# A change to a kernel

A Trainium2 kernel in raw Bass. Each change is traced through the code before it is run; then its result is given, and at the end why.

## The inputs

From the reference program:

~~~python
D_MODEL = 1024
BATCH = 1
SEQ = 1024
DEPTH = 1
GRID_W = 64
CTX_LEN = 256
N_HEADS = 8
N_KV_HEADS = 2
HEAD_DIM = 64
GROUP = N_HEADS // N_KV_HEADS
ATTN_W = N_HEADS * HEAD_DIM
KV_W = N_KV_HEADS * HEAD_DIM
WINDOW = 128
BLOCK = 128
HYENA_W = D_MODEL // 2
HYENA_ORDER = 2
FILTER_BANDS = 16
FILTER_EMB = 1 + 2 * FILTER_BANDS
FILTER_HIDDEN = 64
DECAY_TARGET = 1e-2
FAST_DECAY_PCT = 0.3
SLOW_DECAY_PCT = 1.5
ROPE_BASE = 10000.0
AXIS_ROT = HEAD_DIM // 2
N_EXPERTS = 16
EC_CAPACITY = 2
D_FF = 2048
N_BRANCHES = 2
EPS = 1e-6
NEG = -1e30
OFF_Q = 3 * HYENA_W
OFF_K = OFF_Q + ATTN_W
OFF_V = OFF_K + KV_W
OFF_G = OFF_V + KV_W
IN_W = OFF_G + N_BRANCHES * D_MODEL
kernel_name = 'hybrid_hyena_swa_ec_dit_layer'
~~~

The reference program's inputs, by name, type and shape:

~~~text
x: float32 [1, 1024, 1024]
c: float32 [1, 1024]
ctx: float32 [1, 256, 1024]
c_ctx: float32 [1024]
ada_w: float32 [1, 1024, 6144]
ada_b: float32 [1, 6144]
norm1: float32 [1, 1024]
norm2: float32 [1, 1024]
w_in: float32 [1, 1024, 4352]
conv_w: float32 [1, 3, 1536]
conv_b: float32 [1, 1536]
filt_w1: float32 [1, 33, 64]
filt_b1: float32 [1, 64]
filt_w2: float32 [1, 64, 64]
filt_b2: float32 [1, 64]
filt_w3: float32 [1, 64, 64]
filt_b3: float32 [1, 64]
filt_freq: float32 [1, 64]
filt_out: float32 [1, 64, 2048]
hyena_bias: float32 [1, 2, 512]
q_norm: float32 [1, 64]
k_norm: float32 [1, 64]
attn_sink: float32 [1, 8]
w_branch_a: float32 [1, 512, 1024]
w_branch_b: float32 [1, 512, 1024]
w_out: float32 [1, 1024, 1024]
router: float32 [1, 1024, 16]
w_gate: float32 [1, 16, 1024, 2048]
w_up: float32 [1, 16, 1024, 2048]
w_down: float32 [1, 16, 2048, 1024]
~~~

## The kernel

This version passes the check below. Parts that the changes do not touch are left out, as marked.

~~~python
from contextlib import ExitStack
import numpy as np
import concourse.bass as bass
from concourse import mybir
P = 128
D = 1024
L = 1024
LC = 256
KD = D // P
NT = L // P
NTC = LC // P
NTA = NT + NTC
LA = L + LC
HY = 512
NCH = HY // P
HC = HY // 2
ORD = 2
LQ = L // 4
# ... lines 19 to 21 left out
HD = 64
# ... lines 23 to 26 left out
CAP = 2 * L // NE
# ... lines 28 to 30 left out
EMB = 1 + 2 * BANDS
FH = 64
# ... lines 33 to 37 left out
H2 = 2 * FH
NEG = -1e30
GRID_W = 64
NG = NH + NKV
GRP = NH // NKV
ROT = HD // 2
# ... lines 44 to 54 left out
G_UNITS = 2 * D // UW
UNITS = QKV_UNITS + HY_UNITS + G_UNITS
FH2 = FF // D
HU = 4
# ... lines 59 to 70 left out
def shape_constants():
    f = np.float32
    t = np.linspace(0.0, 1.0, L, dtype=f)[:, None]
    w = (f(2.0 * np.pi) * np.arange(L, dtype=f)[:, None] / f(L)).astype(f)
    fr = np.linspace(1e-4, BANDS - 1, BANDS, dtype=f)[None, :]
    feat = np.concatenate([t, np.cos((fr * w).astype(f)), -np.sin((fr * w).astype(f))], axis=-1).astype(f)
# ... lines 77 to 79 left out
    order = np.concatenate([np.arange(q, L, 4) for q in range(4)])
    row = np.repeat(np.arange(L // GRID_W, dtype=f), GRID_W)
    col = np.tile(np.arange(GRID_W, dtype=f), L // GRID_W)
    inv = (f(10000.0) ** (-np.arange(0, ROT, 2, dtype=f) / f(ROT))).astype(f)
    ang = np.concatenate([row[:, None] * inv, col[:, None] * inv], axis=-1).astype(f)
    fq = np.pi * (2 * np.arange(LQ)[None, :] + 1) / (2 * L)
# ... lines 86 to 93 left out
    return {
        "sel": sel.reshape(NH, -1),
        "feat": np.ascontiguousarray(feat[order].T),
        "decay": np.ascontiguousarray((decay[order] / f(L)).reshape(NT, P, HY).transpose(1, 0, 2).reshape(P, -1)),
# ... lines 98 to 102 left out
def build(nc, A, out):
    root = ExitStack()
    with root:
        taken = []
        def sem(name):
            taken.append(nc.alloc_semaphore(name=name))
            return taken[-1]
# ... lines 110 to 114 left out
            def sb(name, shape, dt=F32):
                return stack.enter_context(nc.sbuf_tensor(name, shape, dt))
# ... lines 117 to 120 left out
        sb, _ = scope(root)
        g["z_dram"] = nc.dram_tensor("z_dram", [OFF_Q, L], F32).ap()
        g["gate_dram"] = nc.dram_tensor("gate_dram", [2 * D, L], F32).ap()
        g["yb_dram"] = nc.dram_tensor("yb_dram", [NH * HD, L], F32).ap()
        g["mb_dram"] = nc.dram_tensor("mb_dram", [D, L // 2], F32).ap()
        g["xn2_dram"] = nc.dram_tensor("xn2_dram", [L, D], F32).ap()
        g["ident"] = sb("ident", [P, P])
        g["ones"] = sb("ones", [P, P])
        g["cols1"] = sb("cols1", [P, 80])
# ... lines 130 to 132 left out
        g["g1row"] = sb("g1row", [P, D])
        g["g2row"] = sb("g2row", [P, D])
        right, filters = ExitStack(), ExitStack()
        g["hid"] = right.enter_context(nc.sbuf_tensor("hid", [H2, L // 2], F32, side="right"))
        with ExitStack() as s12:
            sb12, _ = scope(s12)
            g["qkv"] = sb12("qkv", [P, NTA, QKV])
            g["sil"] = sb12("sil", [P, 2, KD])
            with ExitStack() as s:
                sbh, _ = scope(s)
                with ExitStack() as below:
                    g["ada"] = scope(below)[0]("ada", [P, 2 * D // 512, KD, 512])
# ... lines 145 to 147 left out
            g["tf"] = right.enter_context(nc.sbuf_tensor("dft_in", [P, 10, FC, LQ], F32, side="right"))
# ... lines 149 to 152 left out
        with ExitStack() as s:
            sby, _ = scope(s)
            with ExitStack() as below:
                sbw, _ = scope(below)
                g["wo_hi"], g["wo_lo"] = (sbw(n, [P, KD, D], F32R) for n in ("wo_hi", "wo_lo"))
            g["ya"] = sby("ya", [P, NCH, L])
            with ExitStack() as below:
                sbw, _ = scope(below)
                g["yb"], g["wa"], g["wb"] = (sbw(n, [P, NCH, D]) for n in ("yb_in", "w_a", "w_b"))
            hyena(g, right, filters)
            g["late"] = root.enter_context(nc.sbuf_tensor("late", [P, L], F32, side="right"))
            g["affT"] = g["late"][0:AFF, 0:L // 2]
            with ExitStack() as below:
                g["mT_hi"], g["mT_lo"] = (below.enter_context(nc.sbuf_tensor(n, [P, KD, L], F32R, side="right"))
                                          for n in ("mT_hi", "mT_lo"))
            g["ring"] = root.enter_context(nc.sbuf_tensor("ring", [P, RAW, 2048], F32, side="right"))
# ... lines 169 to 180 left out
def front(g):
    nc, sem, A = g["nc"], g["sem"], g["A"]
    ident, ones, cols1, cols2, mod = g["ident"], g["ones"], g["cols1"], g["cols2"], g["mod"]
    h_hi, h_lo, sil, qkv = g["h_hi"], g["h_lo"], g["sil"], g["qkv"]
    GROUPS = [(h, k) for h in range(3) for k in range(KD)]
    SECTIONS = 2 * D // 512
# ... lines 187 to 189 left out
    groups += [(2, t, None) for t in range(NTA)]
# ... lines 191 to 201 left out
    with ExitStack() as s:
        sb, ps = g["scope"](s)
        sig = sb("sig", [P, 2 * KD])
        ss, rt, r0, tt = (sb(n, [P, NTA]) for n in ("ss", "rt", "r0", "tt"))
        scale = sb("mod_scale", [P, KD, 2])
        ssq, root, rstd, tmp = (sb(n, [P, NTA, NG]) for n in ("ssq", "q_root", "rstd", "q_tmp"))
        w = sb("w_raw", [P, 2, KD, UW])
        w_hi, w_lo = [sb("w_hi0", [P, KD, UW], F32R)], [sb("w_lo0", [P, KD, UW], F32R)]
        with ExitStack() as below:
# ... lines 211 to 213 left out
            ub = sbb("ub", [P, L + 2])
            work = sbb("work", [P, 4 * NG * ROT])
            zs = sbb("zs", [P, 2, L])
            ada2 = sbb("ada_rest", [P, KD, UW])
            acc = sbb("ada_acc", [P, 2, UW])
            wrow = sbb("wrow", [P, NG, HD])
            cos, sin = sbb("cos", [P, NT, ROT]), sbb("sin", [P, NT, ROT])
            xn = sbb("xn", [P, NG, HD])
# ... lines 222 to 228 stand in the diff
        sq = work[:, 0:NG * HD]
        rope = [work[:, NG * ROT * i:NG * ROT * (i + 1)].rearrange("p (h d) -> p h d", d=ROT) for i in range(4)]
        spare = g["qkv"][:].rearrange("p t n -> p (t n)")
        feat, w1 = spare[0:EMB, 0:L], spare[0:EMB, L:L + 2 * H2].rearrange("e (a h) -> e a h", a=2)
        w2, w3 = (spare[0:H2, 6144 + H2 * i:6144 + H2 * i + H2] for i in range(2))
        vec = spare[0:H2, 6144 + 2 * H2:6144 + 2 * H2 + 4]
# ... lines 235 to 250 stand in the diff
        sig_ready, sil_ready = sem("sig_ready"), sem("sil_ready")
        section_done, section_copied, mod_t = sem("section_done"), sem("section_copied"), sem("mod_t")
        mod_ready = sem("mod_ready")
        ss_ready, root_ready, norm_step, xn_ready = sem("ss_ready"), sem("root_ready"), sem("norm_step"), sem("xn_ready")
        x_t, h_f, h_f_act, hi_ready, lo_ready = sem("x_t"), sem("h_f"), sem("h_f_act"), sem("h_hi_ready"), sem("h_lo_ready")
        def tokens(h):
            return (512 * h, 512) if h < 2 else (L, LC)
# ... lines 258 to 268 left out
        ADA = 4 * D // UW
# ... lines 270 to 274 left out
        with nc.Block() as block:
            @block.sync
            def _(sp):
                at = 0
                for name, n in (("ada_b", 48), ("norm1", 8), ("norm2", 8), ("c", 8)):
                    sp.dma_start(rows1[at:at + n, :], A[name].rearrange("o (j p) -> (o j) p", p=P)).then_inc(rows_in, 16)
                    at += n
                sp.dma_start(rows1[at:at + 8, :], A["c_ctx"].rearrange("(j p) -> j p", p=P)).then_inc(rows_in, 16)
# ... lines 283 to 303 stand in the diff
                    c = unit_column(u)
                    sp.dma_start(w[:, u % 2], A["w_in"][0][:, c:c + UW].rearrange("(k p) n -> p k n", p=P))\
                      .then_inc(w_in[u % 2], 16)
                load(0)
                load(1)
# ... lines 309 to 315 left out
                for u in range(UNITS):
                    if 3 <= u + 2 < UNITS:
                        load(u + 2)
                    for m in ada_parts(u):
                        if m:
                            sp.wait_ge(acc_ready, m)
                        c = 2 * D + UW * m
                        sp.dma_start(ada2[:], A["ada_w"][0][:, c:c + UW].rearrange("(k p) n -> p k n", p=P))\
# ... lines 324 to 332 left out
            def _(pool):
                pool.memset(ident[:], 0.0).then_inc(consts, 1)
                pool.memset(ones[:], 1.0).then_inc(consts, 1)
                pool.wait_ge(consts, 2)
                pool.affine_select(out=ident[:], in_=ident[:], compare_op=ALU.not_equal, fill=1.0, base=0,
                                   pattern=[[-1, P]], channel_multiplier=1).then_inc(consts, 1)
                pool.memset(spare[0:H2, L:L + 2 * H2], 0.0).then_inc(f_zero, 1)
                pool.memset(spare[0:H2, 6144:6144 + 2 * H2], 0.0).then_inc(f_zero, 1)
# ... lines 341 to 356 stand in the diff
                        act.wait_ge(group_done, last[u - 2])
                    act.activation(w_hi[u % 2][:], w[:, u % 2], ACT.Copy).then_inc(w_hi_ready, 1)
                def evacuate(i):
                    u, c, h = groups[i]
                    act.wait_ge(group_done, i + 1)
                    src = pz[:, bank(i), :]
                    if u < QKV_UNITS:
                        act.activation(qkv[:, c, UW * u:UW * u + UW], src[:, 0:UW], ACT.Copy).then_inc(evacuated, 1)
                    elif u < QKV_UNITS + HY_UNITS:
# ... lines 366 to 368 left out
                        act.activation(ub[:, 1 + 512 * h:513 + 512 * h], src, ACT.Copy).then_inc(evacuated, 1)
                    else:
# ... lines 371 to 375 left out
                        act.activation(gs[:, n % 2, 512 * h:512 * h + 512], src, ACT.Sigmoid).then_inc(evacuated, 1)
# ... lines 377 to 380 left out
                def sine(layer):
                    act.wait_ge(f_step, 6 * (layer + 1))
                    act.activation(hid[:], un, ACT.Sin).then_inc(sin_ready, 1)
                for t in range(NTA):
                    act.wait_ge(x_in[t // 2], 16)
# ... lines 386 to 398 stand in the diff
                for i, (h, k) in enumerate(GROUPS):
                    a, n = tokens(h)
                    if i % 2:
                        v = int(h == 2)
                        act.wait_ge(x_t, i + 1)
                        if i >= 3:
                            act.wait_ge(lo_ready, i - 2)
                        act.activation(hf[:, i % 3, :n], p_x[:, i % 3, :n], ACT.Identity, bias=mod[:, k, v:v + 1],
# ... lines 407 to 410 left out
                    act.activation(h_hi[:, k, a:a + n], hf[:, i % 3, :n], ACT.Copy).then_inc(hi_ready, 1)
# ... lines 412 to 434 left out
            def _(dve):
                dve.wait_ge(rows_t, 1)
                dve.tensor_copy(cols1[:], p_rows[:, 0:80]).then_inc(cols_ready, 1)
                dve.tensor_copy(cols2[:], p_rows[:, 80:136]).then_inc(cols_ready, 1)
                dve.wait_ge(sig_ready, 1)
                dve.wait_ge(cols_ready, 2)
                dve.tensor_tensor(sil[:].rearrange("p s k -> p (s k)"), cols1[:, 64:80], sig[:], ALU.mult)\
                   .then_inc(sil_ready, 1)
                def weights_low(u):
                    dve.wait_ge(w_hi_ready, u + 1)
                    dve.tensor_tensor(w_lo[u % 2][:], w[:, u % 2], w_hi[u % 2][:].bitcast(F32), ALU.subtract)\
                       .then_inc(w_lo_ready, 1)
                def filter_layer(layer):
                    at = 6 * layer
                    dve.wait_ge(fz_ready, layer + 1)
                    if layer:
                        dve.wait_ge(sin_ready, layer)
                    dve.tensor_scalar(un, p_f[:], vec[:, layer:layer + 1], vec[:, 3:4], ALU.add, ALU.mult)\
                       .then_inc(f_step, 1)
                    dve.wait_ge(f_step, at + 1)
                    dve.tensor_scalar(kn, un, 1.0 / TWO_PI, MAGIC, ALU.mult, ALU.add).then_inc(f_step, 1)
                    dve.wait_ge(f_step, at + 2)
                    dve.tensor_scalar(kn, kn, -MAGIC, None, ALU.add).then_inc(f_step, 1)
                    dve.wait_ge(f_step, at + 3)
                    dve.scalar_tensor_tensor(out=un, in0=kn, scalar=-PI_HI, in1=un, op0=ALU.mult, op1=ALU.add)\
                       .then_inc(f_step, 1)
                    dve.wait_ge(f_step, at + 4)
                    dve.scalar_tensor_tensor(out=un, in0=kn, scalar=-PI_LO, in1=un, op0=ALU.mult, op1=ALU.add)\
# ... lines 463 to 477 stand in the diff
                dve.wait_ge(mod_ready, 2)
                for v in range(2):
                    dve.scalar_tensor_tensor(out=scale[:, :, v], in0=mod[:, 8:16, v], scalar=1.0,
                                             in1=cols1[:, 48:56], op0=ALU.add, op1=ALU.mult).then_inc(mod_ready, 1)
                dve.wait_ge(mod_ready, 4)
                def modulate(i):
# ... lines 484 to 488 left out
                    dve.tensor_scalar(hf[:, i % 3, :n], p_x[:, i % 3, :n], scale[:, k, v:v + 1], mod[:, k, v:v + 1],
                                      ALU.mult, ALU.add).then_inc(h_f, 1)
                def low_part(i):
# ... lines 492 to 494 left out
                    dve.tensor_tensor(h_lo[:, k, a:a + n], hf[:, i % 3, :n], h_hi[:, k, a:a + n].bitcast(F32),
                                      ALU.subtract).then_inc(lo_ready, 1)
                for i in range(len(GROUPS)):
                    if i % 2 == 0:
# ... lines 499 to 504 stand in the diff
                        weights_low(1)
                low_part(len(GROUPS) - 1)
                def ada_part(m):
                    dve.wait_ge(ada2_in, 16 * (m + 1))
# ... lines 509 to 511 left out
                    dve.tensor_scalar(a, ada2[:, 0, :], sil[:, 0, 0:1], None, ALU.mult).then_inc(acc_step, 1)
                    for k in range(1, KD):
                        dve.wait_ge(acc_step, (KD - 1) * m + k)
                        dve.scalar_tensor_tensor(out=a, in0=ada2[:, k, :], scalar=sil[:, 0, k:k + 1], in1=a,
                                                 op0=ALU.mult, op1=ALU.add)\
                           .then_inc(acc_step if k < KD - 1 else acc_ready, 1)
                def head_squares(i):
                    a = 0 if i < NT else NH
                    w_ = (NG - a) * HD
                    src = qkv[:, i, HD * a:HD * NG]
                    if i:
                        dve.wait_ge(ssq_ready, i + 1)
                    dve.tensor_tensor(sq[:, 0:w_], src, src, ALU.mult).then_inc(sq_ready, 1)
# ... lines 525 to 528 left out
                def norm_heads(i):
# ... lines 530 to 550 left out
                    s_ = sin[:, i, :].unsqueeze(1).broadcast_to([P, NG, ROT])
                    even, odd = xn[:, :, 0:HD:2], xn[:, :, 1:HD:2]
                    for r, a, b in zip(rope, (even, odd, even, odd), (c, s_, s_, c)):
# ... lines 554 to 558 left out
                def gate_rows():
                    dve.wait_ge(sums_done, ADA)
                    dve.tensor_tensor(mod[:, 16:48, 0], p_mod[:, 0:32], cols1[:, 16:48], ALU.add).then_inc(mod2_ready, 1)
                    dve.wait_ge(mod2_ready, 1)
                    dve.scalar_tensor_tensor(out=g["A2"][:], in0=mod[:, 32:40, 0], scalar=1.0, in1=cols1[:, 56:64],
# ... lines 564 to 568 left out
                    for q in range(4):
# ... lines 570 to 572 left out
                        dve.tensor_tensor(diag[:, q % 2], ident[:].unsqueeze(1).broadcast_to([P, 4, P]),
# ... lines 574 to 581 left out
                for u in range(UNITS):
                    if 2 <= u + 1 < UNITS:
                        weights_low(u + 1)
# ... lines 585 to 589 left out
                    if u == QKV_UNITS:
                        dve.wait_ge(small_in, 16 * (NG + 2))
                        dve.wait_ge(evacuated, first[QKV_UNITS])
                        for i in range(NTA):
                            head_squares(i)
                        dve.wait_ge(ssq_ready, NTA + 1)
# ... lines 596 to 598 left out
                    if QKV_UNITS < u <= QKV_UNITS + NTA:
# ... lines 600 to 602 left out
                    for c in range(2):
# ... lines 604 to 612 left out
                        dve.tensor_scalar(t1, b[:, 1:L + 1], cols2[:, 12 + n:13 + n], cols2[:, 36 + n:37 + n],
                                          ALU.mult, ALU.add).then_inc(conv_step, 1)
                        dve.wait_ge(conv_step, 2 * n + 1)
                        dve.scalar_tensor_tensor(out=t1, in0=b[:, 0:L], scalar=cols2[:, n:n + 1], in1=t1,
                                                 op0=ALU.mult, op1=ALU.add).then_inc(conv_step, 1)
                        dve.wait_ge(conv_step, 2 * n + 2)
                        dve.scalar_tensor_tensor(out=zs[:, n % 2, :], in0=b[:, 2:L + 2], scalar=cols2[:, 24 + n:25 + n],
# ... lines 620 to 623 left out
            def _(pe):
                def column_sums(m):
                    pe.wait_ge(acc_ready, m + 1)
                    for c in range(2):
                        mm = pe.matmul(p_mod[:, 2 * m + c:2 * m + c + 1], acc[:, m % 2, P * c:P * c + P], ones[:, 0:1],
                                       start=True, stop=True)
                    mm.then_inc(sums_done, 1)
                def project(i):
# ... lines 632 to 641 left out
                    for k in range(KD):
                        if h is None:
                            mm = three(pe, pz[:, bank(i), 0:UW], h_hi[:, k, P * c:P * c + P], h_lo[:, k, P * c:P * c + P],
                                       hi[:, k, :], lo[:, k, :], k == 0, k == KD - 1)
                        else:
                            mm = three(pe, pz[:, bank(i), :], hi[:, k, P * c:P * c + P], lo[:, k, P * c:P * c + P],
# ... lines 648 to 657 left out
                            pe.wait_ge(g_copied, q)
                        pe.matmul(p_g[:], ones[:], diag[:, q % 2].rearrange("p k n -> p (k n)"), start=True, stop=True)\
                          .then_inc(g_done, 1)
                pe.wait_ge(consts, 3)
                pe.wait_ge(rows_in, 80)
# ... lines 663 to 689 stand in the diff
                        pe.matmul(p_f[:], w3, hid[:], start=True, stop=True).then_inc(fz_ready, 1)
                    if i >= 3:
                        pe.wait_ge(h_f_act if (i - 3) % 2 else h_f, (i - 3) // 2 + 1)
                    tiles = range(4 * h, min(4 * h + 4, NTA))
                    pe.wait_ge(xn_ready, tiles[-1] + 1)
                    for n, t in enumerate(tiles):
                        mm = pe.transpose(p_x[:, i % 3, P * n:P * n + P], x[:, t, P * k:P * k + P], ident[:])
# ... lines 697 to 713 left out
def attention(g):
    nc, sem, A = g["nc"], g["sem"], g["A"]
    ident, qkv = g["ident"], g["qkv"]
    U = NT * NH
    SC = HD ** -0.5
    with ExitStack() as s:
        sb, ps = g["scope"](s)
# ... lines 721 to 753 left out
        def rows(kv):
            return slice(HD * kv, HD * kv + HD)
# ... lines 756 to 762 left out
        with nc.Block() as block:
            @block.sync
            def _(sp):
# ... lines 766 to 768 left out
                for h in range(2):
                    sp.dma_start(fout[FH * h:FH * h + FH].rearrange("h a b c -> h (a b c)"), A["filt_out"][0])\
# ... lines 771 to 800 left out
            def _(act):
                def q_high(n, bank):
# ... lines 803 to 805 left out
                    for kv in range(NKV):
                        ins = act.activation(qS[rows(kv), n % 3, kv].rearrange("p j t -> p (j t)"), bank[rows(kv), :],
                                             ACT.Copy)
                    ins.then_inc(qk_hi, 1)
                def k_high(job, src):
                    a, b = KEYS[job]
                    act.wait_ge(qk_turned, job)
                    for kv in range(NKV):
                        ins = act.activation(kS[rows(kv), kv, a:b], src[rows(kv), 0:b - a], ACT.Copy)
                    ins.then_inc(qk_hi, 1)
                def k_beside(job):
                    a, b = KEYS[job]
                    act.wait_ge(qk_hi, job)
                    for kv in range(NKV):
                        ins = act.activation(kS[rows(1 - kv), kv, a:b], kS[rows(kv), kv, a:b].bitcast(F32), ACT.Copy)
# ... lines 821 to 824 left out
                def context_copy(u):
# ... lines 826 to 830 left out
                    act.activation(pT[:, n % 2, kv, 3:5, j, :], p_c[:, 0:LC].rearrange("p (c t) -> p c t", t=P), ACT.Copy)\
# ... lines 832 to 835 left out
                def output_copy(n):
# ... lines 837 to 839 left out
                    act.activation(o_raw[:], p_o[:], ACT.Copy).then_inc(o_copied, 1)
# ... lines 841 to 864 left out
            def _(dve):
                def q_low(n, bank):
                    dve.wait_ge(qk_hi, q_job(n))
                    for kv in range(NKV):
                        ins = dve.tensor_tensor(qS[rows(1 - kv), n % 3, kv].rearrange("p j t -> p (j t)"), bank[rows(kv), :],
                                                qS[rows(kv), n % 3, kv].rearrange("p j t -> p (j t)").bitcast(F32),
                                                ALU.subtract)
                    ins.then_inc(qk_lo, 1)
                def k_low(job, src):
                    a, b = KEYS[job]
                    dve.wait_ge(qk_hi, job)
                    for kv in range(NKV):
                        ins = dve.tensor_tensor(k_lo[rows(kv), kv, a:b], src[rows(kv), 0:b - a],
                                                kS[rows(kv), kv, a:b].bitcast(F32), ALU.subtract)
# ... lines 879 to 921 left out
                for kv in range(NKV):
                    dve.tensor_scalar(k_lo[rows(1 - kv), kv], g["ones"][rows(1 - kv), 0:1].to_broadcast([HD, LA]), 0.0, None,
# ... lines 924 to 954 left out
            def _(pe):
                def turn_q(n, bank):
                    for j in range(GRP):
                        mm = pe.transpose(bank[:, P * j:P * j + P], qkv[:, n, P * j:P * j + P], ident[:])
                    mm.then_inc(qk_turned, 1)
                def turn_k(tiles, bank):
                    for i, t in enumerate(tiles):
                        mm = pe.transpose(bank[:, P * i:P * i + P], qkv[:, t, HD * NH:HD * NG], ident[:])
# ... lines 963 to 967 left out
                def scores(u):
# ... lines 969 to 972 left out
                    keys = slice(LC + P * b[0], LC + P * b[-1] + P)
# ... lines 974 to 986 left out
                def turn_probs(u):
# ... lines 988 to 991 left out
                    for i in range(c):
                        mm = pe.transpose(p_w[:, P * i:P * i + P], probs[:, u % 3, P * i:P * i + P], ident[:])
# ... lines 994 to 996 left out
                    for i in range(NTC):
                        at = P * (c + i)
                        mm = pe.transpose(p_c[:, P * i:P * i + P], probs[:, u % 3, at:at + P], ident[:])
# ... lines 1000 to 1020 left out
                def turn_r(n):
# ... lines 1022 to 1025 left out
                    pe.transpose(p_q[0:NH, 0:P], r[:, n % 2], ident[:]).then_inc(r_turned, 1)
# ... lines 1027 to 1068 left out
        mm = pe.matmul(out, table[:, h, P * c:P * c + P], x[:, h], start=first and h == 0, stop=last and h == FC - 1)
    return mm
def spectra(g, KS, ti):
    nc, sem, A = g["nc"], g["sem"], g["A"]
    hid, fpm, decay, tf, ya = g["hid"], g["fpm"], g["decay"], g["tf"], g["ya"]
    SETS = 2 * ORD
    with ExitStack() as s:
        sb, ps = g["scope"](s)
# ... lines 1077 to 1079 left out
        half = sb("k_half", [P, 2, 2, 2, HC])
# ... lines 1081 to 1093 left out
        with nc.Block() as block:
# ... lines 1095 to 1108 left out
            def _(pe):
                def filters(i):
                    o, ch = i // 2, HC * (i % 2)
                    for q in range(2):
# ... lines 1113 to 1115 left out
                        for h in range(FC):
                            at = 2 * P * q + P * h
                            for half_ in range(2):
                                rows = slice(FH * half_, FH * half_ + FH)
                                b = pj[:, (n + half_) % 4, h].rearrange("p (z n) -> p z n", z=2)
                                mm = pe.matmul(b, hid[rows, at:at + P], fpm[rows, o, :, ch:ch + HC], start=True, stop=True)
# ... lines 1122 to 1152 left out
            def _(act):
                for i in range(SETS):
                    for c in range(FC):
# ... lines 1156 to 1159 left out
                        act.activation(cp[:, k % 2].rearrange("p z n -> p (z n)"), pj[:, n % 4, 0], ACT.Copy)\
                           .then_inc(cp_ready, 1)
            @block.vector
            def _(dve):
                def filters(i):
# ... lines 1165 to 1167 left out
                    for q in Q:
# ... lines 1169 to 1174 left out
                        if q == 0:
# ... lines 1176 to 1180 left out
                            dve.scalar_tensor_tensor(out=row0[:], in0=bias[:, i % 2], scalar=2.0 / L, in1=row0[:],
# ... lines 1182 to 1188 left out
                def spectrum(i):
                    for c in range(FC):
# ... lines 1191 to 1196 left out
                        dve.tensor_tensor(half[:, k % 2, 0], cp[:, k % 2], other, ALU.add).then_inc(half_ready, 1)
                        dve.tensor_tensor(half[:, k % 2, 1], cp[:, k % 2], other, ALU.subtract).then_inc(freed, 1)
# ... lines 1199 to 1204 left out
                        dve.tensor_tensor(k4[:, 0], half[:, k % 2], odd, ALU.add).then_inc(ks_ready, 1)
                        dve.tensor_tensor(k4[:, 1], half[:, k % 2], odd, ALU.subtract).then_inc(freed, 1)
# ... lines 1207 to 1214 left out
def convolve(g, KS, ti):
    nc, sem, A = g["nc"], g["sem"], g["A"]
    ident, ya, tf = g["ident"], g["ya"], g["tf"]
    SETS = 2 * ORD
    N = SETS * FC
    with ExitStack() as s:
        sb, ps = g["scope"](s)
# ... lines 1222 to 1226 left out
        gate = sb("gate_in", [P, 2, L])
# ... lines 1228 to 1245 left out
        with nc.Block() as block:
            @block.sync
            def _(sp):
# ... lines 1249 to 1258 left out
                def load_merge_input(i, tile, src):
                    sp.wait_ge(spec_ready, 2 * FC * (i + 1))
                    sp.dma_start(tile[:], src.rearrange("(c p) n -> p c n", p=P)).then_inc(g["merge_in"], 16)
# ... lines 1262 to 1278 left out
            def _(pe):
                def turn(i):
                    if i >= 2:
                        pe.wait_ge(gated, 2 * (i - 1))
                    for par in range(2):
                        for q2 in range(2):
# ... lines 1285 to 1287 left out
                            for h in range(FC):
                                for j in range(2):
                                    at = 4 * P * h + 2 * q2 + par
                                    to = HC * h + P * j
                                    mm = pe.transpose(pj[:, n % 2, to:to + P],
                                                      ya[:, 2 * (i % 2) + j, at:at + 4 * P - 3:4], ident[:])
# ... lines 1294 to 1359 left out
            def _(act):
                def turned(i):
                    for par in range(2):
                        for q2 in range(2):
                            n = first_bank("turn", i) + 2 * par + q2
                            act.wait_ge(filled, n + 1)
                            act.activation(ut[:, i % 2, par, q2].rearrange("p h n -> p (h n)"), pj[:, n % 2], ACT.Copy)\
                               .then_inc(emptied, 1)
                def transformed(k):
                    for odd in range(2):
                        for bank in range(2):
# ... lines 1371 to 1374 left out
                            act.activation(cp[:, odd, bank], pj[:, n % 2], ACT.Copy).then_inc(emptied, 1)
                def branch(j):
# ... lines 1377 to 1379 left out
                    act.activation(staged[:], p_b[:, j % 2], ACT.Copy).then_inc(branch_read, 1)
# ... lines 1381 to 1404 left out
            def _(dve):
                half = wa[:].rearrange("p o (a z) n -> p o a z n", z=2)
                uv = wb[:].rearrange("p u (g z) n -> p u g z n", z=2)
                steps = 0
                def spectral(k):
# ... lines 1410 to 1412 left out
                    for odd in range(2):
                        dve.wait_ge(emptied, first_bank("forward", k) + 2 * odd + 2)
                        one, other = (cp[:, odd, bank].rearrange("p (z n) -> p z n", z=2) for bank in range(2))
                        dve.tensor_tensor(half[:, odd, 0], one, other, ALU.add).then_inc(step, 1)
                        if odd:
                            dve.tensor_tensor(half[:, 1, 1, 1], one[:, 0], other[:, 0], ALU.subtract).then_inc(step, 1)
                            dve.tensor_tensor(half[:, 1, 1, 0], one[:, 1], other[:, 1], ALU.subtract).then_inc(x_read, 1)
                        else:
                            dve.tensor_tensor(half[:, 0, 1], one, other, ALU.subtract).then_inc(x_read, 1)
# ... lines 1422 to 1427 left out
                    dve.tensor_tensor(x4[:, 0], half[:, 0], half[:, 1], ALU.add).then_inc(step, 1)
                    dve.tensor_tensor(x4[:, 1], half[:, 0], half[:, 1], ALU.subtract).then_inc(step, 1)
# ... lines 1430 to 1451 left out
                def gating(i):
                    dve.wait_ge(b_done, FC * (i + 1))
                    s_ = i % 2
                    dve.wait_ge(gate_in, 16 * (i + 1))
                    for j in range(2):
                        dve.tensor_tensor(ya[:, 2 * s_ + j, :].rearrange("p (n q) -> p n q", q=4),
# ... lines 1458 to 1465 left out
def merge(g):
    nc, sem, A = g["nc"], g["sem"], g["A"]
    ident, mod, A2, ring = g["ident"], g["mod"], g["A2"], g["ring"]
    ya, yb, wa, wb = g["ya"], g["yb"], g["wa"], g["wb"]
    mT_hi, mT_lo, wo_hi, wo_lo = g["mT_hi"], g["mT_lo"], g["wo_hi"], g["wo_lo"]
    wo = ring[:, 0:4].rearrange("p s n -> p (s n)").rearrange("p (k n) -> p k n", n=D)
    XB = 2
    with ExitStack() as s:
        sb, ps = g["scope"](s)
        sb("merge_inputs", [P, 3, NCH, D])
        x_new = sb("x_new", [P, XB, D])
        step = sb("m_step", [P, D])
        mb = step[:].rearrange("p (b n) -> p b n", b=2)
        xn = sb("x_normed", [P, 2, D])
# ... lines 1480 to 1482 left out
        junk = g["late"]
# ... lines 1484 to 1497 left out
        v_step, rt_ready, xn_ready = sem("v2_step"), sem("rt2_ready"), sem("xn2_ready")
# ... lines 1499 to 1515 left out
        def half(n):
            return slice(512 * n, 512 * n + 512)
        logit_bank = pj[:, 3, 0, 0:NT * NE].rearrange("p (t e) -> p t e", e=NE)
        with nc.Block() as block:
            @block.sync
            def _(sp):
                for i in range(M):
# ... lines 1523 to 1525 left out
                    sp.dma_start(gates[:, i % 2], g["gate_dram"][:, half(h)]
# ... lines 1527 to 1532 left out
                for t in range(NT):
                    if t >= XB:
                        sp.wait_ge(x_stored[t % XB], 16 * (t // XB))
                        sp.wait_ge(xn_ready, t - XB + 1)
# ... lines 1537 to 1547 left out
                sp.dma_start(g["out"][0, L - P:L, :], x_new[:, (NT - 1) % XB, :]).then_inc(x_stored[(NT - 1) % XB], 16)
# ... lines 1549 to 1553 left out
            def _(pe):
                def project(t, n):
# ... lines 1556 to 1561 left out
                    for k in range(KD):
                        at = slice(P * t, P * t + P)
                        mm = three(pe, pj[:, t % 2, n], mT_hi[:, k, at], mT_lo[:, k, at],
                                   wo_hi[:, k, half(n)], wo_lo[:, k, half(n)], k == 0, k == KD - 1)
                    return mm
                pe.wait_ge(g["merge_in"], 48)
                for kind, t in jobs:
# ... lines 1569 to 1585 left out
                    elif kind == "h":
                        pe.wait_ge(xn_ready, t + 1)
# ... lines 1588 to 1607 left out
            def _(act):
                def out_high(k, n):
                    act.activation(wo_hi[:, k, half(n)], wo[:, k, half(n)], ACT.Copy).then_inc(wo_high, 1)
                for i in range(M):
# ... lines 1612 to 1617 left out
                    act.activation(mT_hi[:, j, half(h)], ta[:, i % 2], ACT.Copy).then_inc(mt_hi, 1)
# ... lines 1619 to 1621 left out
                for t in range(NT):
# ... lines 1623 to 1625 left out
                    act.activation(junk[:], x_new[:, t % XB, :], ACT.Square, accum_out=ss[:, t:t + 1]).then_inc(sq_ready, 1)
                    act.wait_ge(v_step, 6 * t + 1)
                    act.activation(rt[:, t:t + 1], ss[:, t:t + 1], ACT.Sqrt).then_inc(rt_ready, 1)
                    act.wait_ge(xn_ready, t + 1)
# ... lines 1630 to 1638 left out
            def _(dve):
# ... lines 1640 to 1673 left out
                def new_rows(t):
# ... lines 1675 to 1684 left out
                    dve.tensor_scalar(ss[:, c], ss[:, c], 1.0 / D, EPS, ALU.mult, ALU.add).then_inc(v_step, 1)
# ... lines 1686 to 1690 left out
                    dve.tensor_scalar(xn[:, t % 2, :], xt, rs[:, c], None, ALU.mult).then_inc(xn_ready, 1)
# ... lines 1692 to 1725 left out
def load_unit(sp, g, e, i):
    if i < GU:
        c, q = divmod(i, 2 * HU)
        w = g["A"]["w_gate"] if q < HU else g["A"]["w_up"]
        rows, columns = slice(256 * (q % HU), 256 * (q % HU) + 256), slice(D * c, D * c + D)
    else:
        j = i - GU
        w, rows, columns = g["A"]["w_down"], slice(256 * j, 256 * j + 256), slice(0, D)
    src = w[0][bass.ds(e, 1), rows, columns].rearrange("e (k p) n -> p (e k) n", p=P)
    sp.dma_start(g["ring"][:, i % RAW].rearrange("p (k n) -> p k n", k=2), src).then_inc(g["raw_in"][i % RAW], 16)
def choice(g):
    nc, sem = g["nc"], g["sem"]
    aff, ident = g["affT"], g["ident"]
    R = CAP // 8
    with ExitStack() as s:
        sb, ps = g["scope"](s)
# ... lines 1742 to 1750 left out
        with nc.Block() as block:
# ... lines 1752 to 1785 left out
            def _(pe):
                pe.wait_ge(as_float, 1)
                pe.transpose(p_c[:, 0, 0:AFF], vals[:], ident[0:AFF, 0:AFF])
                pe.transpose(p_c[:, 0, 256:256 + AFF], idx_f[:], ident[0:AFF, 0:AFF]).then_inc(turned, 1)
# ... lines 1790 to 1793 left out
def experts(g):
    nc, sem, A = g["nc"], g["sem"], g["A"]
    ident, A2, mod, g2row = g["ident"], g["A2"], g["mod"], g["g2row"]
    idx, gate, ring, raw_in = g["idx"], g["gate"], g["ring"], g["raw_in"]
    with ExitStack() as s:
        sb, ps = g["scope"](s)
# ... lines 1800 to 1823 left out
        with nc.Block() as block:
# ... lines 1825 to 1863 left out
            def _(act):
                def high_part(e, i, before=None):
# ... lines 1866 to 1868 left out
                    act.activation(r_hi[:, i % PARTS], ring[:, i % RAW], ACT.Copy).then_inc(hi_ready, 1)
                def turn_x(e, q, n, bank):
# ... lines 1871 to 1876 left out
                    act.activation(x_hi[:, 4 * q:4 * q + 4, :], xf[:, q], ACT.Copy).then_inc(turn_hi, 1)
                def body(e, first, last):
                    for i in range(EU):
# ... lines 1880 to 1887 left out
                        if i in TURN_AT:
# ... lines 1889 to 1894 left out
                            act.activation(a_hi[:, 4 * q:4 * q + 4, :].rearrange("p k m -> p (k m)"), p_t[:, q % 2],
                                           ACT.Copy).then_inc(turn_hi, 1)
# ... lines 1897 to 1902 left out
            def _(dve):
# ... lines 1904 to 1915 left out
                def body(e, first, last):
                    for i in range(EU):
# ... lines 1918 to 1946 left out
                        if i == EU - 1:
                            dve.wait_ge(gate_ready, e + 1)
                            for h in range(2) if last else (slice(0, D),):
                                half = slice(512 * h, 512 * h + 512) if last else h
# ... lines 1951 to 2036 left out
def kernel(**inputs):
# ... lines 2038 to 2042 left out
    A = {n[3:]: nc.dram_tensor(n, a.shape, mybir.dt.from_np(a.dtype), kind="ExternalInput").ap()
# ... lines 2044 to 2048 left out
~~~

## The check

Each version is built for the chip and then run in the instruction-level simulator with its race detector on. The run must end, and the outputs must be finite and agree with the reference within bounds. A version can fail by a data race, a semaphore race, a deadlock, NaN or inf, wrong values, a read of memory that it has not written, or a refusal by the build. The simulator fills memory that was never written with NaN and refuses most reads of bytes that still belong to an earlier tile. The race detector takes semaphore waits and drains, with what follows from them, as order. Queue order serves between TensorE's matmuls and transposes, except in the row-tile case below; on another engine it does not order a compute instruction's write after an earlier compute instruction's read, whatever the distance. It also counts as data races, when nothing orders them, two engines on one PSUM bank and 32-partition quadrant, reads included; two matmuls from different row tiles of one tiling mode into one bank and quadrant; and two Pool instructions in which different Q7 cores both read or both write the same 16 partitions, the cores being counted from each operand's start partition. A wait on an engine's compute instruction covers its earlier compute instructions. Most reads of SBUF or PSUM bytes last written under another tensor's name are refused, padding included.

## Change 1, to the kernel above

~~~diff
--- before.py
+++ after.py
@@ -222,7 +222,7 @@
         x = sb("x_in", [P, NTA, D])
         hf = sb("hf", [P, 3, 512])
         rows1, rows2 = sb("rows1", [80, P]), sb("rows2", [56, P])
-        sb("rest", [P, 1024])
+        junk = sb("junk", [P, D])[:]
         t1 = work[:, 0:L]
         gs = zs
         diag = work[:, 0:D].rearrange("p (b k n) -> p b k n", b=2, k=4)
@@ -235,16 +235,15 @@
         mod_rows = spare[0:2, 3072:3072 + 512 * SECTIONS].rearrange("o (s n) -> o s n", n=512)
         ada = g["ada"]
         un, kn, hid = spare[0:H2, 5120:5632], spare[0:H2, 5632:6144], g["hid"]
-        junk = hf[:].rearrange("p a n -> p (a n)")[:, 0:D]
         p_rows = ps("p_rows", [P, 512])
         p_f = p_g = p_rows
         p_mod = ps("p_mod", [P, 512])
         pz = ps("p_z", [P, BANKS, 512])
-        p_sec, p_x = pz[:, 0:2], pz[:, 3:6]
+        p_sec, p_x = pz[:, 0:3], pz[:, 3:6]
         rows_in, rows2_in = sem("rows_in"), sem("rows2_in")
         f_zero, f_in = sem("f_zero"), sem("f_in")
         fz_ready, f_step, sin_ready = sem("fz_ready"), sem("f_step"), sem("sin_ready")
-        ada_in = [sem(f"ada_in{i}") for i in range(SECTIONS)]
+        ada_in = [sem(f"ada_in{i}") for i in range(2 * SECTIONS)]
         x_in = [sem(f"x_in{i}") for i in range(NTA // 2)]
         consts = sem("consts")
         rows_t, cols_ready = sem("rows_t"), sem("cols_ready")
@@ -283,21 +282,26 @@
                 sp.dma_start(rows2[0:36, :], A["conv_w"].rearrange("o r (j p) -> (o r j) p", p=P)).then_inc(rows2_in, 16)
                 sp.dma_start(rows2[36:48, :], A["conv_b"].rearrange("o (j p) -> (o j) p", p=P)).then_inc(rows2_in, 16)
                 sp.dma_start(rows2[48:56, :], A["hyena_bias"].rearrange("o r (j p) -> (o r j) p", p=P)).then_inc(rows2_in, 16)
-                def load_section(i):
-                    sp.dma_start(ada[:, i], A["ada_w"][0][:, 512 * i:512 * i + 512].rearrange("(k p) n -> p k n", p=P))\
-                      .then_inc(ada_in[i], 16)
+                def load_section(i, half):
+                    rows = slice(D // 2 * half, D // 2 * half + D // 2)
+                    src = A["ada_w"][0][rows, 512 * i:512 * i + 512].rearrange("(k p) n -> p k n", p=P)
+                    sp.dma_start(ada[:, i, KD // 2 * half:KD // 2 * half + KD // 2], src).then_inc(ada_in[2 * i + half], 16)
                 def load_x(i):
                     src = A["x"][0, 2 * P * i:2 * P * i + 2 * P, :] if 2 * i < NT else A["ctx"][0]
                     sp.dma_start(x[:, 2 * i:2 * i + 2, :], src.rearrange("(t p) d -> p t d", p=P)).then_inc(x_in[i], 16)
-                load_section(0)
+                load_section(0, 0)
+                load_section(0, 1)
                 load_x(0)
-                load_section(1)
+                load_section(1, 0)
+                load_section(1, 1)
                 load_x(1)
                 load_x(2)
-                load_section(2)
+                load_section(2, 0)
                 load_x(3)
+                load_section(2, 1)
                 load_x(4)
-                load_section(3)
+                load_section(3, 0)
+                load_section(3, 1)
                 def load(u):
                     if u >= 2:
                         sp.wait_ge(w_lo_ready, u - 1)
@@ -341,16 +345,17 @@
             @block.scalar
             def _(act):
                 act.dma_start(feat, A["feat"]).then_inc(f_in, 16)
+                act.wait_ge(f_zero, 2)
+                for h in range(2):
+                    act.dma_start(w1[:, h, FH * h:FH * h + FH], A["filt_w1"][0]).then_inc(f_in, 16)
+                act.wait_ge(cols_ready, 1)
+                act.activation(sig[:], cols1[:, 64:80], ACT.Sigmoid).then_inc(sig_ready, 1)
                 for i, n in enumerate(("filt_b1", "filt_b2", "filt_b3", "filt_freq")):
                     for h in range(2):
                         act.dma_start(vec[FH * h:FH * h + FH, i:i + 1], A[n].rearrange("o h -> h o")).then_inc(f_in, 16)
-                act.wait_ge(f_zero, 2)
                 for h in range(2):
-                    act.dma_start(w1[:, h, FH * h:FH * h + FH], A["filt_w1"][0]).then_inc(f_in, 16)
                     for t, n in ((w2, "filt_w2"), (w3, "filt_w3")):
                         act.dma_start(t[FH * h:FH * h + FH, FH * h:FH * h + FH], A[n][0]).then_inc(f_in, 16)
-                act.wait_ge(cols_ready, 1)
-                act.activation(sig[:], cols1[:, 64:80], ACT.Sigmoid).then_inc(sig_ready, 1)
                 def high_part(u):
                     act.wait_ge(w_in[u % 2], 16 * (u // 2 + 1))
                     if u >= 2:
@@ -386,13 +391,10 @@
                     if t:
                         act.wait_ge(ss_ready, t)
                     act.activation(junk, x[:, t, :], ACT.Square, accum_out=ss[:, t:t + 1]).then_inc(ss_ready, 1)
-                    if t == 3:
+                    if t == 5:
                         sine(0)
                 act.wait_ge(norm_step, 1)
                 act.activation(rt[:], ss[:], ACT.Sqrt).then_inc(root_ready, 1)
-                for s_ in range(SECTIONS):
-                    act.wait_ge(section_done, s_ + 1)
-                    act.activation(mod_rows[:, s_, :], p_sec[0:2, s_ % 2, :], ACT.Copy).then_inc(section_copied, 1)
                 sine(1)
                 high_part(0)
                 act.wait_ge(mod_ready, 4)
@@ -463,15 +465,24 @@
                        .then_inc(f_step, 1)
                     dve.wait_ge(f_step, at + 5)
                     dve.tensor_scalar(un, un, 3.1415925, -3.1415925, ALU.min, ALU.max).then_inc(f_step, 1)
+                def copy_section(s_):
+                    dve.wait_ge(section_done, s_ + 1)
+                    dve.tensor_copy(mod_rows[:, s_, :], p_sec[0:2, s_ % 3, :]).then_inc(section_copied, 1)
+                def norm_tokens(a, b):
+                    for t in range(a, b):
+                        dve.tensor_scalar(x[:, t, :], x[:, t, :], r0[:, t:t + 1], None, ALU.mult).then_inc(xn_ready, 1)
+                copy_section(0)
+                copy_section(1)
                 dve.wait_ge(f_in, 16 * 15)
                 filter_layer(0)
+                filter_layer(1)
+                copy_section(2)
                 dve.wait_ge(ss_ready, NTA)
                 dve.tensor_scalar(ss[:], ss[:], 1.0 / D, EPS, ALU.mult, ALU.add).then_inc(norm_step, 1)
                 inverse_root(dve, root_ready, norm_step, 1, ss[:], rt[:], r0[:], tt[:])
-                for t in range(NTA):
-                    dve.tensor_scalar(x[:, t, :], x[:, t, :], r0[:, t:t + 1], None, ALU.mult).then_inc(xn_ready, 1)
-                filter_layer(1)
-                weights_low(0)
+                norm_tokens(0, 5)
+                copy_section(3)
+                norm_tokens(5, 7)
                 dve.wait_ge(mod_t, 1)
                 for v in range(2):
                     dve.tensor_tensor(mod[:, 0:16, v], p_mod[:, v:32:2], cols1[:, 0:16], ALU.add).then_inc(mod_ready, 1)
@@ -499,6 +510,10 @@
                         modulate(i)
                     if i:
                         low_part(i - 1)
+                    if i == 2:
+                        norm_tokens(7, NTA)
+                    if i == 6:
+                        weights_low(0)
                     if i == 8:
                         filter_layer(2)
                     if i == 12:
@@ -663,27 +678,32 @@
                 pe.wait_ge(rows2_in, 48)
                 pe.transpose(p_rows[:, 0:80], rows1[:], ident[0:80, 0:80])
                 pe.transpose(p_rows[:, 80:136], rows2[:], ident[0:56, 0:56]).then_inc(rows_t, 1)
-                pe.wait_ge(f_in, 16 * 15)
-                pe.wait_ge(cols_ready, 2)
-                pe.matmul(p_f[:], w1[:, 0, :], feat[:, 0:512], start=True, stop=False)
-                pe.matmul(p_f[:], w1[:, 1, :], feat[:, 512:L], start=False, stop=True).then_inc(fz_ready, 1)
+                def turn_section(s_):
+                    pe.wait_ge(section_copied, s_ + 1)
+                    for c in range(4 * s_, 4 * s_ + 4):
+                        mm = pe.transpose(p_mod[:, 2 * c:2 * c + 2], mod_rows[:, s_, P * (c % 4):P * (c % 4) + P],
+                                          ident[0:2, 0:2])
+                    return mm
                 pe.wait_ge(sil_ready, 1)
                 for s_ in range(SECTIONS):
                     if s_ == 2:
+                        pe.wait_ge(f_in, 16 * 15)
+                        pe.wait_ge(cols_ready, 2)
+                        pe.matmul(p_f[:], w1[:, 0, :], feat[:, 0:512], start=True, stop=False)
+                        pe.matmul(p_f[:], w1[:, 1, :], feat[:, 512:L], start=False, stop=True).then_inc(fz_ready, 1)
+                    if s_ == 3:
                         pe.wait_ge(sin_ready, 1)
                         pe.matmul(p_f[:], w2, hid[:], start=True, stop=True).then_inc(fz_ready, 1)
-                    pe.wait_ge(ada_in[s_], 16)
-                    if s_ >= 2:
-                        pe.wait_ge(section_copied, s_ - 1)
+                        pe.wait_ge(section_copied, 1)
                     for k in range(KD):
-                        mm = pe.matmul(p_sec[0:2, s_ % 2, :], sil[:, :, k], ada[:, s_, k, :],
+                        if k % (KD // 2) == 0:
+                            pe.wait_ge(ada_in[2 * s_ + k // (KD // 2)], 16)
+                        mm = pe.matmul(p_sec[0:2, s_ % 3, :], sil[:, :, k], ada[:, s_, k, :],
                                        start=k == 0, stop=k == KD - 1)
                     mm.then_inc(section_done, 1)
-                pe.wait_ge(section_copied, SECTIONS)
-                for c in range(4 * SECTIONS):
-                    mm = pe.transpose(p_mod[:, 2 * c:2 * c + 2], mod_rows[:, c // 4, P * (c % 4):P * (c % 4) + P],
-                                      ident[0:2, 0:2])
-                mm.then_inc(mod_t, 1)
+                    if s_:
+                        turn_section(s_ - 1)
+                turn_section(SECTIONS - 1).then_inc(mod_t, 1)
                 for i, (h, k) in enumerate(GROUPS):
                     if i == 6:
                         pe.wait_ge(sin_ready, 2)
~~~

### Trace

1. Hunks in diff order.
   - `sb("rest", [P, 1024])` becomes `junk = sb("junk", [P, D])[:]`, and the alias of `junk` onto `hf` goes.
   - `p_sec` grows from `pz[:, 0:2]` to `pz[:, 0:3]`; `ada_in` grows from 4 to 8 semaphores.
   - SP: each `ada` section is loaded as two halves of 4 k-blocks.
   - ACT start: w1 DMAs and the sigmoid move ahead of the `vec`, w2 and w3 DMAs.
   - ACT: `sine(0)` moves from t == 3 to t == 5; section copies are removed.
   - DVE: `copy_section`, `norm_tokens`, `filter_layer(1)` earlier, `weights_low(0)` at i == 6, tiles 7 to 9 normalised at i == 2.
   - PE: `turn_section` interleaved, filter matmuls moved one section later, half-section waits.

2. Junk. Old and new tensors are both 1024 fp32, 4096 bytes per partition at the same place in the allocation order, so the footprint is unchanged. The ACT squares write it, each later one behind `act.wait_ge(ss_ready, t)`, which orders the write-after-write. Does a later tensor over these bytes race? The `sbb` tensors appear to share this area. Every DVE step after `dve.wait_ge(ss_ready, NTA)` follows all ten squares, and so does every PE transpose, through `xn_ready`. The guards of the `wrow`, `cos` and `sin` loads are among the left-out lines. By the visible sizes those tensors lie near `hf`, which is live to group 23, but that placement is only an estimate. Nothing printed shows an unguarded writer.

3. `hf` is now written only from group 0 on. Its first readers are `low_part` and the ACT high copy, each after the writes of `modulate` or the Identity activation. No read of unwritten bytes appears.

4. Half-section DMAs. Half 0 takes rows 0:512 into k 0:4, half 1 rows 512:1024 into k 4:8; `(k p) n` gives k = 4 on both sides. The semaphore index is 2*i + half, from 0 to 7. PE waits `ada_in[2 * s_ + k // 4]` for 16 at k = 0 and k = 4: section 0 uses 0 and 1, section 2 uses 4 and 5, section 3 uses 6 and 7. Each semaphore has one DMA, so 16 means landed, as the Trainium skill's DMA page requires. Four more semaphores are allocated; the total is not printed.

5. ACT start. `f_in` receives feat 1, w1 2, vec 8, w2 and w3 4: 15 DMAs, and both waits ask for 16 * 15. Are w1, w2 and w3 written after the zeroing? `act.wait_ge(f_zero, 2)` stands before all of them; `vec` at 6400 lies outside the memset range 6144:6400. The new early `act.wait_ge(cols_ready, 1)` depends on rows, consts and the transposes only, none of which need ACT. No cycle there.

6. PSUM banks of the sections. Sections 0, 1, 2, 3 use pz banks 0, 1, 2, 0. `p_x` is `pz[:, 3:6]`, disjoint. Section 3 overwrites bank 0, which DVE reads in `copy_section(0)`. PE issues `pe.wait_ge(section_copied, 1)` first, and `turn_section(1)` has already waited for 2. While DVE reads bank 1, PE can be writing bank 2 or `p_mod` or `p_f`, all other banks. Later projections into banks 0 to 2 follow `turn_section(3)`, which waited for 4.

7. `mod_rows`. It is spare columns 3072:5120 on partitions 0:2; `un` starts at 5120 and `w1` ends at 1280. DVE `tensor_copy` PSUM to SBUF in fp32 is legal. PE reads section s_ after `section_copied` >= s_ + 1, so the writer changed but the order holds. Transposes c = 0..15 fill `p_mod` columns 0:32 exactly as before, and DVE reads them after `mod_t`, attached to the last transpose. PE matmuls complete in program order by the Trainium skill's tensor engine page, so this covers all.

8. Filter bank `p_f` = `p_rows`. The layer 0 matmul keeps `cols_ready` >= 2, covering both DVE reads of `p_rows`. Layer 1 waits `sin_ready` 1; that follows `f_step` 6, after DVE read `p_f`. In `filter_layer(1)`, `un` is overwritten behind `sin_ready` 1 and `kn` behind `f_step` 7. `sine(1)` overwrites `hid` after `f_step` 12, which follows `fz_ready` 2, PE's read of `hid`. Layer 2 at i == 6 waits `sin_ready` 2.

9. Is there a cycle? By hand:
   - PE section 0, section 1, then `turn_section(0)` needs copied 1. DVE `copy_section(0)` and `(1)` need done 1 and 2. They proceed.
   - PE s_ = 2: filter layer 0 gives `fz_ready` 1, section 2 gives done 3, `turn_section(1)` needs copied 2, already met.
   - DVE `filter_layer(0)` reaches `f_step` 6; ACT at t = 5 performs `sine(0)`. Squares 0 to 5 need only x loads, so ACT arrives.
   - PE s_ = 3: `sin_ready` 1, `fz_ready` 2, section 3 gives done 4, then `turn_section(2)` needs copied 3.
   - DVE `filter_layer(1)` needs `fz_ready` 2, issued before that turn; then `copy_section(2)` needs done 3. Copied 3 arrives.
   - DVE waits `ss_ready` 10; ACT finishes squares 6 to 9, then waits `norm_step` 1 and does Sqrt. DVE normalises 0 to 4, `copy_section(3)` needs done 4. PE's last turn gets copied 4 and sets `mod_t`.
   All waits close.

10. Groups. i = 0..7 need `xn_ready` 4; i = 8..15 need 8; i = 16..23 need 10. Before the loop it is 7. DVE at i == 2 adds three after `low_part(1)`. Can DVE be stuck before i == 2 behind a PE wait for 8? PE transposes for i = 0 to 2 need only 4, and their buffers are fresh. No cycle. Writes to x tiles 7 to 9 follow all ACT squares through the `ss_ready` wait, and PE reads them only after `xn_ready`. Increments still come in tile order, so counts mean the right tiles.

11. `weights_low(0)` at i == 6. It waits `w_hi_ready` 1 from `high_part(0)`, which ACT issues right after `sine(1)` and before the group loop; that needs only `load(0)`. SP's `load(2)` waits `w_lo_ready` 1, now later. Does anything up to DVE i == 6 need a transfer behind it? The printed work there uses x, `ada`, `sil`, w of unit 0 and filter data, all issued earlier. PE projection needs h of all eight k, hence groups 0 to 7, so it cannot precede i == 6. `weights_low(1)` still follows at i == 12, keeping `w_lo_ready` in order.

12. `h_hi` and `h_lo` may lie over `ada`, whose allocation scope ends early. Their writes follow `mod_ready` 4, hence `mod_t`, hence every section matmul and, through it, all eight `ada_in` waits. Closed.

13. Same-engine data hazards on DVE. `r0` is read by `norm_tokens` right after `inverse_root`, whose body is left out; the call and its arguments are unchanged, and later reads only add distance. `scale` and `mod` waits are untouched. The sums for `mod` still use `p_mod` after `mod_t`.

14. Weighing. No printed line yields a race, cycle or wrong count. The riskiest new access is section 3 writing PSUM bank 0 after DVE's copy, closed by `pe.wait_ge(section_copied, 1)`; next is the late normalisation of tiles 7 to 9, closed by the `xn_ready` waits of groups 8 onward. The residue is unseen guards over the junk bytes and the semaphore total. The forecast is that it passes.

Verdict before the run: it passes the check (chance of passing: 88 in 100).

### Result

The version passed the check. It also gave the right result on a Trainium2 chip.

## Why change 1 passed

A near version failed with a semaphore race:

~~~text
SemaphoreRace: PE (I-1392) waits for semaphore $107 ada_in0 >= 16, which can be met by SP (I-60) (incremented it to 16) and also by SP (I-61) (incremented it to 32): on hardware the wait may pass after either.
~~~

From that version to this one:

~~~diff
--- before.py
+++ after.py
@@ -244,5 +244,5 @@
         f_zero, f_in = sem("f_zero"), sem("f_in")
         fz_ready, f_step, sin_ready = sem("fz_ready"), sem("f_step"), sem("sin_ready")
-        ada_in = [sem(f"ada_in{i}") for i in range(SECTIONS)]
+        ada_in = [sem(f"ada_in{i}") for i in range(2 * SECTIONS)]
         x_in = [sem(f"x_in{i}") for i in range(NTA // 2)]
         consts = sem("consts")
@@ -286,5 +286,5 @@
                     rows = slice(D // 2 * half, D // 2 * half + D // 2)
                     src = A["ada_w"][0][rows, 512 * i:512 * i + 512].rearrange("(k p) n -> p k n", p=P)
-                    sp.dma_start(ada[:, i, KD // 2 * half:KD // 2 * half + KD // 2], src).then_inc(ada_in[i], 16)
+                    sp.dma_start(ada[:, i, KD // 2 * half:KD // 2 * half + KD // 2], src).then_inc(ada_in[2 * i + half], 16)
                 def load_x(i):
                     src = A["x"][0, 2 * P * i:2 * P * i + 2 * P, :] if 2 * i < NT else A["ctx"][0]
@@ -698,5 +698,5 @@
                     for k in range(KD):
                         if k % (KD // 2) == 0:
-                            pe.wait_ge(ada_in[s_], 16 * (1 + k // (KD // 2)))
+                            pe.wait_ge(ada_in[2 * s_ + k // (KD // 2)], 16)
                         mm = pe.matmul(p_sec[0:2, s_ % 3, :], sil[:, :, k], ada[:, s_, k, :],
                                        start=k == 0, stop=k == KD - 1)
~~~

The easiest place to break was the split of each `ada` section into two DMAs with nothing waiting between them. In the near version both halves did `.then_inc(ada_in[i], 16)`, and PE waited for `16 * (1 + k // (KD // 2))`, that is 16 before k = 0 and 32 before k = 4. The message shows the first of these: `ada_in0 >= 16` can be met by SP I-60 or by SP I-61. The Trainium skill's DMA page gives the reason: a DMA's increments come from up to 16 engines that finish independently, so with two DMAs in flight on one semaphore, increments of the second can fill the count while part of the first is still missing. PE could then multiply k-blocks 0 to 3 before they land.

This version allocates `2 * SECTIONS` = 8 semaphores, increments `ada_in[2 * i + half]` once, and waits on `ada_in[2 * s_ + k // (KD // 2)]` for 16. Each semaphore has one DMA, so only that DMA's full completion meets the wait. The other new risk, section 3 reusing PSUM bank 0 (3 % 3), is held by `pe.wait_ge(section_copied, 1)`, and already by the waits of `turn_section(0)` and `turn_section(1)`, which PE passes before section 3; a version without the explicit wait is not shown.

The trace in hindsight. The forecast was right. Step 4 decided it: one DMA per semaphore, indices 0 to 7, each waited for 16. Step 3 holds: the x loads and squares do not touch `hf`. False, step 1: "filter matmuls moved one section later"; layer 1 moves from `s_ == 2` to `s_ == 3`, but layer 0 moves from before the section loop to `s_ == 2`, two sections later. False as worded, step 2: "so does every PE transpose, through `xn_ready`"; that holds for the transposes of x, while the `rows1` and `rows2` transposes and `turn_section` do not wait for `xn_ready`. Neither slip changes the forecast. Step 2 rested on left-out guards and an estimated placement of the tensors over the junk bytes; step 12 on an allocation scope partly left out; step 13 on the unseen body of `inverse_root`. The pass settles these for the simulator, and that the semaphore total fits the build. Step 8's reading of `hid` (PE done before `sine(1)` through `fz_ready` 2 and `f_step` 12) recounts correctly.

To carry over. When one DMA is split into two that are in flight together, give each its own semaphore, or check that no wait for a partial count can be met by the other's increments.
